# A change to a kernel

A Trainium2 kernel in Tile. Each change is traced through the code before it is run; then its result is given, and at the end why.

## The inputs

From the reference program:

~~~python
D_MODEL = 1024
BATCH = 1
SEQ = 256
DEPTH = 2
CHUNK = 64
Q_BLOCK = 128
HEAD_DIM = 64
MEM_LEN = 256
MEM_HEADS = 4
MEM_W = MEM_HEADS * HEAD_DIM
MIX_W = D_MODEL
BR_W = MIX_W - MEM_W
A_HEADS = BR_W // HEAD_DIM
B_HEADS = BR_W // (2 * HEAD_DIM)
LORA_W = 64
LORA_A = 64
N_A = DEPTH // 2
N_B = DEPTH - N_A
A_SHIFT = 3 * BR_W + LORA_W + LORA_A
A_IN = A_SHIFT + BR_W + 2 * MEM_W
B_IN = 2 * BR_W + 2 * MEM_W
NORM_EPS = 1e-6
LNX_EPS = 64e-5
DEPTH_2 = 1
N_META = 16
D_FF = 2816
RET_HEADS = 4
RET_DK = 256
RET_DV = 512
RET_CHUNK = 128
ATT_HEADS = 8
ATT_DH = 128
IDX_HEADS = 8
IDX_DH = 64
TOPK_MAX = 256
DSA_QBLOCK = 32
ROPE_THETA = 10000.0
EPS = 1e-6
RET_QK = RET_HEADS * RET_DK
RET_V = RET_HEADS * RET_DV
ATT_W = ATT_HEADS * ATT_DH
IDX_Q = IDX_HEADS * IDX_DH
IN_SPLITS = (RET_QK, RET_QK, RET_V, RET_V, ATT_W, ATT_W, ATT_W, IDX_Q, IDX_DH, IDX_HEADS, D_MODEL, D_MODEL)
D_IN = sum(IN_SPLITS)
_drawn_inputs = setup_inputs
def setup_inputs(seed=0):
    out = dict(first_inputs(seed))
    for name, value in second_inputs(seed + 1).items():
        if name != "x":
            out[name + "_2"] = value
    return out
def setup_inputs(seed=0):
    import zlib
    import numpy as np
    out = dict(_drawn_inputs(seed))
    spreads = {}
    factors = {'mem_norm': 7.294,
     'b_lam_q1': 2.758,
     'b_lam_k1': 4.443,
     'ffn1_norm_2': 8.0,
     'mix_norm_2': 5.692,
     'ffn2_norm_2': 21.468,
     'final_norm_2': 8.295}
    for name, (base, spread) in spreads.items():
        noise = np.random.default_rng([zlib.crc32(name.encode()), seed]).standard_normal(out[name].shape)
        drawn = base * np.exp(spread * noise) if base else spread * noise
        out[name] = __import__('jax').numpy.asarray(drawn.astype(out[name].dtype))
    for name, factor in factors.items():
        out[name] = (out[name] * factor).astype(out[name].dtype)
    return out
~~~

## The kernel

This version passes the check below. Parts that the changes do not touch are left out, as marked.

~~~python
import math
from contextlib import ExitStack, nullcontext
from itertools import islice
import numpy as np
import concourse.bass as bass
import concourse.tile as tile
from concourse import mybir
F32 = mybir.dt.float32
F32R = mybir.dt.float32r
I32 = mybir.dt.int32
AF = mybir.ActivationFunctionType
ALU = mybir.AluOpType
AX = mybir.AxisListType
PSUM = bass.MemoryType.PSUM
D = 1024
S = 256
NM = 16
T = S + NM
KT = 8
BIG = 1.0e37
KAPPA = 0.5 * math.exp(-0.5)
LAM_INIT = 0.8 - 0.6 * math.exp(-0.3)
EPS = 1e-6
LNX_EPS = 64e-5
ADD, MUL, SUB, MAX, MIN = ALU.add, ALU.mult, ALU.subtract, ALU.max, ALU.min
PV_SPEC = [
    ("pre_norm", 16), ("post_norm", 16), ("mem_norm", 16), ("kv_norm", 8), ("mu", 19), ("w0", 6), ("a0", 6),
    ("k_k", 6), ("k_a", 6), ("r_k", 6), ("lnx_w", 6), ("lnx_b", 6), ("subln", 1), ("ffn1", 8), ("mix", 8),
    ("ffn2", 8), ("final", 8), ("lamq", 1), ("lamk", 1),
]
PV = {}
_o = 0
for _n, _w in PV_SPEC:
    PV[_n] = _o
    _o += _w
NPV = _o
RS = (0.2740662447456736, -1.1455030286913832, 1.3682845506009778, -1.824370273953474, 3.6487528783626475)
ENG = lambda nc: (nc.vector, nc.gpsimd)
ST = None
HI = (1000, 1000)
WN = [10, 0, 0, 0, 0]
PRE, PRE2 = (6,), ((7, "c"),)
MID = 4
KV3 = (0, 6, 1)
HP = (4, 2)
PX = ()
CAT = [0, 1, 2, 3, 6, 7, 4, 5]
def alibi_slopes(n):
    def pow2(m):
        start = 2.0 ** (-8.0 / m)
        return [start ** (i + 1) for i in range(m)]
    c = 2 ** int(math.floor(math.log2(n)))
    s = pow2(n) if c == n else pow2(c) + pow2(2 * c)[0::2][: n - c]
    return np.array(s, dtype=np.float32)
def make_consts():
    c = {}
    p = np.arange(128)
    f = np.float32
    c["ident"] = np.eye(128, dtype=f)
    t, s = p[:, None], p[None, :]
    m = np.zeros((128, 512), np.int32)
    m[:, 0:128] = (s // 16) < (t // 16)
    m[:, 128:256] = t <= s
    m[:, 256:384] = t < s
    m[:, 384:512] = t <= s
    c["maskA"] = m
    w = p % 32
    cc = np.arange(32)
    c["m32"] = ((cc[None, :] // 16 == w[:, None] // 16) & (cc[None, :] % 16 < w[:, None] % 16)).astype(f)
    c["blk"] = (p[:, None] // 16 == np.arange(8)[None, :]).astype(f)
    c["ind2"] = (p[:, None] // 64 == np.arange(2)[None, :]).astype(f)
    c["ind2T"] = (p[:, None] == p[None, :] // 64).astype(f)
    c["bones"] = (p[:, None] // 64 == p[None, :] // 64).astype(f)
    sl = alibi_slopes(6)
    pos = np.arange(256)
    ab = np.zeros((128, 6, 384), f)
    for h in range(6):
        for half in range(2):
            q = p[:, None] + 128 * half
            k = pos[None, : 128 * (half + 1)]
            b = -sl[h] * np.abs(q - k).astype(f) * f(8.0)
            b = np.where((k // 64) <= (q // 64), b, f(-BIG)).astype(f)
            if half == 0:
                ab[:, h, 0:128] = b
            else:
                ab[:, h, 128:384] = b
    c["alibi"] = ab.reshape(128, 6 * 384)
    at = np.arange(T, dtype=f)
    def rope(d):
        inv = (f(10000.0) ** (-np.arange(0, d, 2, dtype=f) / f(d))).astype(f)
        ang = (at[None, :] * inv[:, None]).astype(f)
        return np.cos(ang).astype(f), np.sin(ang).astype(f)
# ... lines 93 to 102 left out
        def dm(k0, nk, q0, nq):
            k = (k0 + np.arange(nk))[:, None]
            q = (q0 + np.arange(nq))[None, :]
            df = q - k
            return np.where(df >= 0, np.exp(np.float64(log_g[h]) * np.maximum(df, 0)), 0.0).astype(f)
# ... lines 108 to 116 left out
CONST_SHAPES = {k: v.shape for k, v in make_consts().items()}
def both(*streams):
    live = [[g, total, 0.0] for g, total in streams]
    while live:
        s = min(live, key=lambda s: s[2] / s[1])
        try:
            c = next(s[0])
        except StopIteration:
            live.remove(s)
            continue
        s[2] += c
        yield c
def chain(*gens):
    for g in gens:
        yield from g
def weave(*streams):
    for _ in both(*streams):
        pass
class Net:
    def __init__(self, ctx, tc, a, out, taps=None):
# ... lines 137 to 139 left out
        pool = lambda name, bufs=1, **k: ctx.enter_context(tc.tile_pool(name=name, bufs=bufs, **k))
# ... lines 141 to 149 left out
        self.pv = self.cp.tile([128, NPV], F32, name="pv")
        nc.scalar.dma_start(self.pv, a["pv"])
        self.ident = self.const("ident")
        self.ones = self.cp.tile([128, 128], F32, name="ones")
        nc.vector.memset(self.ones, 1.0)
        self.pick = self.cp.tile([128, 11], F32, name="pick")
        nc.gpsimd.memset(self.pick, 0.0)
        nc.gpsimd.memset(self.pick[:, 5:6], 1.0)
    def nm(self, s):
        self.n += 1
        return f"{s}_{self.n}"
    def const(self, name, pool=None, dt=F32):
        t = (pool or self.cp).tile([128, CONST_SHAPES[name][1]], dt, name="c_" + name, tag="c_" + name)
        self.nc.scalar.dma_start(t, self.a["c_" + name])
        return t
    def tap(self, name, ap):
        if name in self.taps:
            self.nc.sync.dma_start(self.taps[name], ap)
    def ps(self, name="ps", tag="g"):
        tag = tag if tag in self.banks else "g"
        return self.pg.tile([128, 512], F32, name=self.nm(name), tag=tag, bufs=self.banks[tag])
    def g(self, name, k):
        return self.pv[:, PV[name] + k: PV[name] + k + 1]
    def first(self, gen, offset=1000):
        while True:
            with self.tc.high_priority(offset=offset):
                try:
                    c = next(gen)
                except StopIteration:
                    return
            yield c
    def wraw(self, src, kn, m):
        raw = self.wps[0].tile([128, 8, 128], F32, name=self.nm("wraw"), tag="wraw", bufs=4)
        self.nc.sync.dma_start(raw[:, :kn, :m], src)
        return raw
    def wload(self, src, kn, m):
# ... lines 186 to 191 left out
        hi = self.wps[i].tile([128, 8, 128], F32R, name=self.nm("whi"), tag=f"whi{i}")
        lo = self.wps[i].tile([128, 8, 128], F32R, name=self.nm("wlo"), tag=f"wlo{i}")
        nc.scalar.copy(hi[:, :kn, :m], raw[:, :kn, :m])
        hold = self.hold[1] if self.hold and self.nw > self.hold[0] else None
        with self.tc.issue_after(hold) if hold else nullcontext():
            nc.vector.tensor_sub(lo[:, :kn, :m], raw[:, :kn, :m], hi[:, :kn, :m].bitcast(F32))
        return hi, lo
    def proj(self, w, j, x, c0=0, c1=S, m=128, ks=None, tag=None):
        nc = self.nc
        src = self.a[w]
        first, last = ks or (0, src.shape[2])
        K = last - first
        ps = self.ps("pmm", tag) if tag else self.pm.tile([128, 512], F32, name=self.nm("pmm"), tag="mm")
        o = ps[:m, 0:c1 - c0]
        n = -(-K // 8)
        base, ext = divmod(K, n)
        k0, done = first, 0
        for i in range(n):
            kn = base + (1 if i < ext else 0)
            hi, lo = self.wload(src[j, :, k0:k0 + kn, :], kn, m)
            for k in range(kn):
# ... lines 213 to 219 left out
    def split(self, pool, x, n, tag, scale=None, lotag=None):
        nc = self.nc
        hi = pool.tile([128, n], F32R, name=self.nm(tag + "h"), tag=tag + "h", bufs=1)
        lo = pool.tile([128, n], F32R, name=self.nm(tag + "l"), tag=lotag or tag + "l", bufs=1)
        if scale is None:
            nc.scalar.copy(hi, x)
            nc.vector.tensor_sub(lo, x, hi[:].bitcast(F32))
        else:
            nc.scalar.activation(hi, x, AF.Copy, scale=scale)
            nc.vector.scalar_tensor_tensor(lo, x, scale, hi[:].bitcast(F32), MUL, SUB)
        return hi, lo
    def mm(self, out, lhsT, rhs, start=True, stop=True):
        return self.nc.tensor.matmul(out, lhsT, rhs, start=start, stop=stop)
    def warm(self, n, after=None, tag="g"):
        if n:
            ps = self.ps("warm", tag)
            with self.tc.issue_after(after.ins) if after else nullcontext():
                for _ in range(n):
                    self.mm(ps[:, 0:128], self.ones, self.ones)
    def rsqrt(self, x, shape, tag):
        nc = self.nc
        p, n = shape
        mk = lambda s, dt=F32: self.sp.tile([128, n], dt, name=self.nm(tag + s), tag=f"rsq{s}{n}")[:p]
# ... lines 243 to 247 left out
        if n <= 4:
            for c in range(n):
                nc.vector.tensor_scalar(d[:, c:c + 1], t[:, c:c + 1], x[:, c:c + 1], -1.0, MUL, ADD)
        else:
            nc.vector.tensor_mul(t, t, x)
            nc.vector.tensor_scalar(d, t, -1.0, None, ADD)
# ... lines 254 to 259 left out
    def toks(self, n):
        return [(i, t0, min(128, n - t0)) for i, t0 in enumerate(range(0, n, 128))]
    def sums(self, acc, k, x, n, last=KT - 1, tag=None, eng=None):
        nc = self.nc
        if tag is None and k == 0:
            sq = self.tp.tile([128, T], F32, name=self.nm("acc"), tag="acc", bufs=1)[:, :n]
        else:
            sq = self.tp.tile([128, T], F32, name=self.nm("sq"), tag="sq")[:, :n]
# ... lines 268 to 275 left out
        elif k in (0, last):
            acc.append(sq)
        else:
            (eng or nc.vector).tensor_add(acc[0], sq, acc[0])
    def rms(self, acc, n, d=D, tag="rn"):
        nc, tt = self.nc, self.toks(n)
        if len(acc) == 1:
            ps = acc[0]
        else:
            ps = self.ps("pst")
            for i, t0, tn in tt:
                for q in range(2):
                    self.pst = self.mm(ps[:tn, 2 * i:2 * i + 1], acc[q][:, t0:t0 + tn], self.ones[:, 0:1], q == 0, q == 1)
        xs = self.sp.tile([128, len(tt)], F32, name=self.nm("xs"), tag="xs%d" % len(tt))
# ... lines 290 to 294 left out
    def spread(self, rs, n, hold=None):
        nc = self.nc
        dg = self.tp.tile([128, T], F32, name=self.nm("dg"), tag="dg", bufs=1)
        ps = self.ps()
        for i, t0, tn in self.toks(n):
            r = nc.vector.tensor_scalar(dg[:tn, t0:t0 + tn], self.ident[:tn, :tn], rs[:tn, i:i + 1], None, MUL)
            if hold is not None:
                self.hold = (self.nw + hold, r.ins)
            self.mm(ps[:, t0:t0 + tn], self.ones[:tn, :], dg[:tn, t0:t0 + tn])
        return ps[:, :n]
    def row(self, rs, n, tag, pool=None, hold=None):
        t = (pool or self.hp).tile([128, T], F32, name=self.nm(tag), tag=tag)[:, :n]
        self.nc.scalar.copy(t, self.spread(rs, n, hold))
        return t
    def gained(self, pool, k, x, g, n, tag, at=None):
        nc = self.nc
        if at:
            hi, lo = at(k)
        else:
            hi = pool.tile([128, n], F32R, name=self.nm(tag + "h"), tag=f"{tag}{k}h", bufs=1)
            lo = pool.tile([128, n], F32R, name=self.nm(tag + "l"), tag=f"{tag}{k}l", bufs=1)
        nc.scalar.activation(hi, x, AF.Copy, scale=g)
        nc.vector.scalar_tensor_tensor(lo, x, g, hi[:, :].bitcast(F32), MUL, SUB)
        return hi, lo
    def next_norm(self, gname, g0, n, tag=None):
        r = self.h = dict(parts=[], acc=[], n=n)
        def after(k, sums=True):
            x = self.xt[k][:, T - n:T]
            r["parts"].append(self.gained(self.hp, k, x, self.g(gname, g0 + k), n, "h"))
            if sums:
                self.sums(r["acc"], k, x, n, tag=tag)
        self.after = after
    def normed(self, hold=None):
        n = self.h["n"]
        with self.tc.high_priority(offset=HI[0]):
            rs = self.rms(self.h["acc"], n)
            return self.h["parts"], rs, self.row(rs, n, "hrow", hold=hold)
    def transpose(self, out, in_):
        p = in_.shape[0]
        b = in_.base_partition() if hasattr(in_, "base_partition") else 0
        self.nc.tensor.transpose(out, in_, self.ident[b:b + p, b:b + p])
    def gate(self, pool, ps, row, tag, bufs=1):
        nc = self.nc
        n = ps.shape[1]
        x = self.tp.tile([128, S], F32, name=self.nm("gx"), tag="gx")[:, :n]
        nc.vector.tensor_mul(x, ps, row)
        th = self.tp.tile([128, S], F32, name=self.nm("th"), tag="th")[:, :n]
        nc.scalar.activation(th, x, AF.Tanh, scale=0.5)
        sg = pool.tile([128, n], F32, name=self.nm(tag), tag=tag, bufs=bufs)
        nc.vector.scalar_tensor_tensor(sg, th, 1.0, x, ADD, MUL)
        return sg
    def mem_load(self, mp, k, what):
        t = mp.tile([128, S], F32, name=self.nm("mem"), tag="mem", bufs=3)
        self.nc.sync.dma_start(t, self.a["memT"][:, k, :])
        return t
    def mem_kv(self, l, pool, mp, kv, tag=None, at=None):
        nc = self.nc
        mk, xs = [], []
        for k in range(KT):
            x = self.mem_load(mp, k, "g")
            g = self.g("mem_norm", 8 * l + k)
            mk.append(self.gained(mp, k, x, g, S, "m", at))
            if l == 0:
                self.sums(xs, k, x, S, eng=ENG(nc)[1])
            yield 0.1
        if l == 0:
            self.mem_rs = self.rms(xs, S)
            self.mem_row = self.row(self.mem_rs, S, "mrow", mp)
            yield 1.0
        kF = kv["k"] = []
        for j in range(2):
            ps = self.proj(f"w_mem_kv{l}", j, mk, tag=tag)
            t = pool.tile([128, S], F32, name=self.nm("mkF"), tag=f"mkF{l}{j}")
            nc.vector.tensor_mul(t, ps, self.mem_row)
            kF.append(t)
            yield 2.6
        vT = kv["v"] = [pool.tile([128, 256], F32, name=self.nm("mvT"), tag=f"mvT{l}{i}") for i in range(2)]
        for j in range(2):
            ps = self.proj(f"w_mem_kv{l}", 2 + j, mk, tag=tag)
            t = self.tp.tile([128, S], F32, name=self.nm("mvF"), tag="gx")
            nc.scalar.copy(t, ps)
            pt = self.ps("pmv")
            for i in range(2):
                self.transpose(pt[:, 128 * i:128 * i + 128], t[:, 128 * i:128 * i + 128])
            for i in range(2):
                nc.scalar.activation(vT[i][:, 128 * j:128 * j + 128], pt[:, 128 * i:128 * i + 128], AF.Copy,
                                     scale=self.mem_rs[:, i:i + 1])
            yield 3.0
    def mem_attn(self, q, kv, gate, pool, res, tmp, tag="mcat"):
        nc = self.nc
        kF, vT = kv["k"], kv["v"]
        for j in range(2):
            es = {}
            for half in range(2):
                t0 = 128 * half
                mx = self.sp.tile([128, 2], F32, name=self.nm("mx"), tag="mx")
                sm = self.sp.tile([128, 2], F32, name=self.nm("sm"), tag="smx")
                pss = [self.ps("pms", "a"), self.ps("pms", "a")]
                for e in range(2):
                    pr = slice(64 * e, 64 * e + 64)
                    self.mm(pss[e][:, 0:256], q[j][pr, t0:t0 + 128], kF[j][pr, :])
                    nc.vector.tensor_reduce(mx[:, e:e + 1], pss[e][:, 0:256], AX.X, MAX)
                nc.vector.tensor_scalar(mx, mx, -0.125, None, MUL)
                for e in range(2):
                    ex = es[half, e] = tmp(8 * j + 2 * half + e)
                    nc.scalar.activation(ex, pss[e][:, 0:256], AF.Exp, bias=mx[:, e:e + 1], scale=0.125,
                                         accum_out=sm[:, e:e + 1])
                nc.vector.reciprocal(sm, sm)
                for e in range(2):
                    nc.vector.tensor_scalar(es[half, e], es[half, e], sm[:, e:e + 1], None, MUL)
                yield 0.9
            pTs = []
            for e in range(2):
                pt = self.ps("pmt", "b")
                for i in range(2):
                    for half in range(2):
                        self.transpose(pt[:, 256 * i + 128 * half:256 * i + 128 * half + 128],
                                       es[half, e][:, 128 * i:128 * i + 128])
                for i in range(2):
                    pT = tmp(8 * j + 4 + 2 * e + i)
                    (nc.vector.tensor_copy if i else nc.scalar.copy)(pT, pt[:, 256 * i:256 * i + 256])
                    pTs.append(pT)
                yield 0.9
            po = self.ps("pmo", "b")
            for e in range(2):
                h = 2 * j + e
                for i in range(2):
                    self.mm(po[64 * e:64 * e + 64, 0:256], vT[i][:, 64 * h:64 * h + 64], pTs[2 * e + i], i == 0, i == 1)
            y = self.tp.tile([128, S], F32, name=self.nm("ym"), tag="th")
            nc.vector.tensor_mul(y, po[:, 0:256], gate[j])
            res[6 + j] = self.split(pool, y, S, f"{tag}{6 + j}", scale=0.5)
            yield 1.8
    def out_start(self, l, cat, ks, nj):
        ys = self.ys = []
        for j in range(nj):
            y = self.hp.tile([128, S], F32, name=self.nm("yo"), tag=f"h{j}l")
            self.nc.scalar.copy(y, self.proj(f"w_out{l}", j, [cat[k] for k in CAT[:ks]], ks=(0, ks)))
            ys.append(y)
            yield 0.32 * ks
    def out_proj(self, l, cat, ks, mid=()):
# ... lines 435 to 437 left out
        for j in range(KT):
            ps = self.proj(f"w_out{l}", j, [cat[k] for k in CAT], ks=(ks if j < nj else 0, KT))
            if j < nj:
                nc.vector.tensor_add(ys[j], ps, ys[j])
            else:
                ys.append(self.hp.tile([128, S], F32, name=self.nm("yo"), tag=f"h{j}l"))
                nc.scalar.copy(ys[j], ps)
            self.sums(acc, j, ys[j], S)
        with self.tc.high_priority(offset=HI[1]):
            b = self.spread(self.rms(acc, S), S, HP[l])
        for _ in mid:
            pass
        for k in range(KT):
            t = self.tp.tile([128, S], F32, name=self.nm("pn"), tag="pn", bufs=2)
            nc.vector.scalar_tensor_tensor(t, ys[k], self.g("post_norm", 8 * l + k), b, MUL, MUL)
            (nc.vector if k in PX else nc.gpsimd).tensor_add(self.xr[k], t, self.xr[k])
            self.after(k)
    def pool(self, es, name, side="left", space=None):
        kw = dict(space=space) if space else dict(side=side)
        return es.enter_context(self.tc.tile_pool(name=name, bufs=1, reuse_waits="tile", **kw))
    def layer0(self, kvs):
        nc = self.nc
        with ExitStack() as es:
            lp = self.pool(es, "l0")
            mk = self.maker(lp)
            core, prep, memp = ExitStack(), ExitStack(), ExitStack()
            p2 = self.pool(prep, "l0p", "right")
            hn = self.h["parts"]
            bsum = [mk(f"bv{j}", [128, S]) for j in range(6)]
            catf = [mk(f"Y{g}", [128, 2, 4, 64]) for g in range(3)]
            p1 = self.pool(core, "l0c")
            st = self._rwkv_setup(self.maker(p1), self.maker(p2), hn)
            row = st["row"]
            gate, qm, gm, cat = {}, [], [], {}
            def gates(js):
                for j in js:
                    gate[j] = self.gate(lp, self.proj("a_w_in", 19 + j, hn), row, f"gate{j}")
                    yield 2.6
            def memq():
                for j in range(2):
                    t = mk(f"qm{j}", [128, S])
                    nc.vector.tensor_mul(t, self.proj("a_w_in", 25 + j, hn), row)
                    qm.append(t)
                    yield 2.6
                for j in range(2):
                    gm.append(self.gate(lp, self.proj("a_w_in", 27 + j, hn), row, f"gm{j}"))
                    yield 2.6
            def join(g):
                for j in (2 * g, 2 * g + 1):
                    pt = self.ps("pyt")
                    for hf in range(2):
                        self.transpose(pt[:, 128 * hf:128 * hf + 128],
                                       catf[g][:, hf, 2 * (j % 2):2 * (j % 2) + 2, :].rearrange("p a b -> p (a b)"))
                    y = self.tp.tile([128, S], F32, name=self.nm("yb"), tag="pn")
                    nc.vector.scalar_tensor_tensor(y, pt[:, 0:S], self.g("lnx_w", j), bsum[j], MUL, ADD)
                    nc.vector.scalar_tensor_tensor(y, y, self.g("lnx_b", j), gate[j], ADD, MUL)
                    hi = mk(f"bv{j}", [128, S], F32R)
                    lo = mk(f"gate{j}", [128, S], F32R)
                    nc.scalar.activation(hi, y, AF.Copy, scale=0.5)
                    nc.vector.scalar_tensor_tensor(lo, y, 0.5, hi[:].bitcast(F32), MUL, SUB)
                    cat[j] = (hi, lo)
                    yield 0.5
            R = [{"Y": catf[g]} for g in range(3)]
            prep_ = lambda g: self._rwkv_prep(st, g, bsum, R[g])
            sub = lambda g: self._rwkv_sub(st, g, R[g])
            keys = lambda g, h: self._rwkv_keys(st, g, h, R[g])
            pre = lambda g, h: self._rwkv_pre(st, g, h, R[g])
            solve = lambda g, h: self.first(self._rwkv_solve(st, g, h, R[g]))
            norm = lambda g: self._rwkv_norm(st, R[g])
            kp = lambda g, h: chain(keys(g, h), pre(g, h))
            ksp = lambda g: chain(keys(g, 0), sub(g), pre(g, 0))
            weave((prep_(0), 24))
            weave((chain(keys(0, 0), sub(0)), 10), (prep_(1), 24))
            weave((chain(pre(0, 0), both((solve(0, 0), 6), (kp(0, 1), 8)), solve(0, 1), norm(0)), 24), (sub(1), 6),
                  (prep_(2), 24))
            prep.close()
            kvp = self.pool(kvs, "kv", "right")
            mp = self.pool(memp, "memp", "right")
            self.kv = [{}, {}]
            old = ["bt0", "bt1", "kt0", "kt1", "vT0", "vT1", "btT", "ktT"]
            def at(k):
                if k < 2:
                    t = p1.tile([128, 2, S], F32R, name=self.nm("m"), tag=f"ar{k}", bufs=3)
                    return t[:, 0, :], t[:, 1, :]
                if k < 6:
                    return [p1.tile([128, S], F32R, name=self.nm("m"), tag=old[2 * k - 4 + i], bufs=3) for i in range(2)]
                return [mp.tile([128, S], F32R, name=self.nm("m"), tag=f"m{2 * k + i}") for i in range(2)]
            kv0 = self.mem_kv(0, kvp, mp, self.kv[0], at=at)
            attn = self.mem_attn(qm, self.kv[0], gm, mp, cat, lambda n: p1.tile(
                [128, S], F32, name=self.nm("mtmp"), tag=old[n % 8], bufs=3))
            weave((chain(keys(1, 0), pre(1, 0), both((solve(1, 0), 6), (kp(1, 1), 8))), 24), (sub(2), 6),
                  (chain(gates((0, 1, 2)), join(0), gates((3, 4, 5))), 18))
            weave((chain(solve(1, 1), norm(1)), 7), (chain(keys(2, 0), pre(2, 0)), 14),
                  (chain(memq(), kv0), 24))
            weave((chain(both((solve(2, 0), 6), (kp(2, 1), 8)), join(1)), 14), (attn, 12))
            weave((self.first(chain(solve(2, 1), norm(2), join(2))), 8), (attn, 10))
            weave((self.out_start(0, cat, 4, 8), 20))
            core.close()
            self.wps = self.wps + [self.pool(es, "weights1")]
            kv1 = self.mem_kv(1, kvp, self.pool(es, "memp1"), self.kv[1], "c")
            for _ in range(KT):
                next(kv1)
            self.next_norm("kv_norm", 0, S, "w")
            self.out_proj(0, cat, 4, islice(kv1, MID))
            hk = self.h["parts"]
            self.kvps = {j: self.proj("w_kv", j, hk) for j in KV3}
            self.hk = self.normed(0)
            weave((kv1, 10))
            memp.close()
    def maker(self, pool):
        return lambda tag, shape, dt=F32, bufs=1: pool.tile(shape, dt, name=self.nm(tag), tag=tag, bufs=bufs)
    def psc(self, name="psc"):
        return self.ps(name, "c")
    def _rwkv_setup(self, mk, mk2, hn):
        nc = self.nc
        p2c = dict(ind2=2, ind2T=128, bones=128)
        c = {}
        for n, w in p2c.items():
            c[n] = mk2("c_" + n, [128, w])
            nc.scalar.dma_start(c[n], self.a["c_" + n])
        for n, w, dt in (("maskA", 512, I32), ("m32", 32, F32), ("blk", 8, F32)):
            c[n] = mk("c_" + n, [128, w], dt)
            nc.scalar.dma_start(c[n], self.a["c_" + n])
        half_pv = mk2("halfpv", [128, 24])
        for i, nme in enumerate(("w0", "a0", "k_a")):
            nc.vector.tensor_scalar(half_pv[:, 6 * i:6 * i + 6], self.pv[:, PV[nme]:PV[nme] + 6], 0.5, None, MUL)
        nc.vector.tensor_scalar(half_pv[:, 18:24], half_pv[:, 12:18], -1.0, 1.0, MUL, ADD)
        MKT = []
        for h in range(8):
            t = mk(f"MK{h}", [128, 512])
            nc.gpsimd.memset(t, 0.0)
            MKT.append(t)
        S1 = mk("S1", [128, 2, 128])
        nc.gpsimd.memset(S1, 0.0)
        st = dict(c=c, half_pv=half_pv, MKT=MKT, nmk=0, S1=S1, hn=hn, mk=mk, mk2=mk2)
        ps = self.proj("a_w_in", 18, hn)
        st["ps"] = {j: self.proj("a_w_in", j, hn, tag="c") for j in PRE}
        for k in range(KT):
            self.sums(self.h["acc"], k, self.xr[k], S, eng=ENG(nc)[0])
        rs = self.rms(self.h["acc"], S)
        with self.tc.issue_after(self.pst.ins):
            st["ps"].update({j: self.proj("a_w_in", j, hn, tag=t) for j, t in PRE2})
        st["row"] = self.row(rs, S, "hrow", hold=ST)
# ... lines 581 to 584 left out
        st.update(wdad=wdad, tw=tw)
        return st
    def _shifted(self, st, jt, dst, ps=None):
        nc, mk = self.nc, st["mk2"]
        if ps is None:
            ps = st["ps"].pop(jt, None) or self.proj("a_w_in", jt, st["hn"])
        z = mk("shz", [128, S + 1], bufs=2)
        nc.gpsimd.memset(z[:, 0:1], 0.0)
        nc.vector.tensor_mul(z[:, 1:S + 1], ps, st["row"])
        d = mk("shd", [128, S])
        nc.gpsimd.tensor_sub(d, z[:, 0:S], z[:, 1:S + 1])
        nc.vector.scalar_tensor_tensor(dst, d, self.g("mu", jt), z[:, 1:S + 1], MUL, ADD)
    def _rwkv_prep(self, st, g, bsum, R=None):
        nc = self.nc
        mk, mk2 = st["mk"], st["mk2"]
        c, half_pv = st["c"], st["half_pv"]
        v3 = lambda t: t[:].rearrange("p (h t) -> p h t", h=2)
        fx = mk("fx", [128, 4], bufs=3)
        vT = [mk(f"vT{i}", [128, 256], bufs=3) for i in range(2)]
        btT, ktT = mk("btT", [128, 256], bufs=3), mk("ktT", [128, 256], bufs=3)
        AR = [mk(f"ar{jj}", [128, 2, 2, 128], bufs=3) for jj in range(2)]
        bt = [mk(f"bt{jj}", [128, 2, 128], bufs=3) for jj in range(2)]
        kt = [mk(f"kt{jj}", [128, 2, 128], bufs=3) for jj in range(2)]
        R.update(AR=AR, bt=bt, kt=kt, vT=vT, btT=btT, ktT=ktT, fx=fx)
# ... lines 609 to 611 left out
        nc.scalar.dma_start(w2a2[64:128, :], self.a["a_a2"][:, gs])
        kF, ta, lx, li, kp = ([mk2(f"{n}{jj}", sh) for jj in range(2)] for n, sh in (
            ("kF", [128, S]), ("ta", [128, S]), ("lx", [128, 2, 130]), ("li", [128, 2, 128]), ("kp", [128, S])))
        pst = self.ps("pkn")
        for jj in range(2):
            j = 2 * g + jj
            self._shifted(st, 6 + j, kF[jj])
            sq = self.tp.tile([128, T], F32, name=self.nm("sq"), tag="sq")[:, :S]
# ... lines 620 to 623 left out
        xs = self.sp.tile([128, 8], F32, name=self.nm("xk"), tag="xk", bufs=2)
        nc.vector.tensor_scalar(xs, pst[:, 0:8], 1e-12, None, MAX)
        rk = self.rsqrt(xs[:], (128, 8), "rk")
        for jj in range(2):
# ... lines 628 to 631 left out
            th = self.tp.tile([128, S], F32, name=self.nm("thw"), tag="th")
# ... lines 633 to 638 left out
            bm = self.sp.tile([128, 2, 2], F32, name=self.nm("bm"), tag="bm")
# ... lines 640 to 653 left out
        for jj in range(2):
# ... lines 655 to 669 left out
            nc.vector.tensor_scalar(t1, ta[jj], half_pv[:, 12 + j:13 + j], half_pv[:, 18 + j:19 + j], MUL, ADD)
            nc.gpsimd.tensor_mul(kp[jj], t1, kF[jj])
            nc.vector.tensor_mul(kt[jj], v3(kp[jj]), li[jj])
            yield 1.0
        for jj in range(2):
# ... lines 675 to 678 left out
            bs = mk2("ka", [128, S])
            nc.gpsimd.tensor_mul(bs, rF, kp[jj])
            bj = mk2("bj", [128, 128])
            nc.scalar.activation(bj, c["bones"], AF.Copy, scale=self.g("r_k", j))
# ... lines 683 to 698 left out
    def _rwkv_sub(self, st, g, R):
        nc = self.nc
        mk, c = st["mk"], st["c"]
        AR, bt = R["AR"], R["bt"]
        pcs = [self.psc("pdg0"), self.psc("pdg1")]
        for e in range(2):
            pr = slice(64 * e, 64 * e + 64)
            for half in range(2):
                for jj in range(2):
                    a = half * 2 + jj
                    for q in range(4):
                        tq = slice(32 * q, 32 * q + 32)
                        self.mm(pcs[e][tq, 32 * a:32 * a + 32], AR[jj][pr, half, 0, tq], bt[jj][pr, half, tq])
        cm = mk("ysq", [128, 8, 64])[:].rearrange("p a b -> p (a b)")[:, 0:256].rearrange("p (a s) -> p a s", a=8)
        for e in range(2):
            nc.vector.tensor_mul(cm.rearrange("p (a e) s -> p e a s", e=2)[:, e],
                                 pcs[e][:, 0:128].rearrange("p (a s) -> p a s", a=4),
                                 c["m32"][:, None, :].to_broadcast([128, 4, 32]))
        yield 3.0
        cd = mk("X", [128, 16, 32])
        nc.gpsimd.memset(cd, 0.0)
        nc.vector.tensor_add(cd[:, :, 0:8].rearrange("p s h -> p h s"), cm[:, :, 0:16], cm[:, :, 16:32])
        ct = mk("ct", [128, 512])
        nc.vector.transpose(ct, cd[:].rearrange("p a b -> p (a b)"))
        ctv = ct[:].rearrange("p (a b c) -> p a b c", a=16, b=2)
        X = mk("X", [128, 16, 2, 16])
        Xf = X[:].rearrange("p a b c -> p (a b c)")
        nc.gpsimd.memset(Xf, 0.0)
        for b in range(2):
            nc.gpsimd.memset(Xf[:, 16 * b:16 * b + 33 * 15 + 1:33], 1.0)
        for i in range(15):
            n = 15 - i
            tm = mk("tm", [128, 128])[:, 0:n * 2 * (i + 1)].rearrange("p (i b s) -> p i b s", i=n, b=2)
            av = ctv[:, i, :, i + 1:16].rearrange("p b i -> p i b")[:, :, :, None].to_broadcast([128, n, 2, i + 1])
            xv = X[:, i:i + 1, :, 0:i + 1].to_broadcast([128, n, 2, i + 1])
            nc.vector.tensor_mul(tm, av, xv)
            nc.vector.tensor_add(X[:, i + 1:16, :, 0:i + 1], X[:, i + 1:16, :, 0:i + 1], tm)
            if i % 5 == 4:
                yield 1.5
        xt = mk("xt", [128, 512], bufs=2)
        nc.vector.transpose(xt, Xf)
        R["xt"] = xt[:].rearrange("p (t h) -> p t h", t=16)
        yield 0.5
    def _rwkv_keys(self, st, g, half, R):
        nc, c = self.nc, st["c"]
        AR, bt, kt = R["AR"], R["bt"], R["kt"]
        MK = R["MK", half] = []
        for i in range(4):
            jj, pr = i // 2, slice(64 * (i % 2), 64 * (i % 2) + 64)
            ps = self.psc("pA")
            self.mm(ps[:, 0:128], AR[jj][pr, half, 0, :], bt[jj][pr, half, :])
            self.mm(ps[:, 128:256], bt[jj][pr, half, :], AR[jj][pr, half, 1, :])
            self.mm(ps[:, 256:512], kt[jj][pr, half, :], AR[jj][pr, half, :, :])
            m = st["MKT"][st["nmk"] % 8]
            st["nmk"] += 1
            nc.vector.copy_predicated(m, c["maskA"], ps)
            MK.append(m)
            yield 0.9
    def _rwkv_pre(self, st, g, half, R):
        nc, mk, c = self.nc, st["mk"], st["c"]
        h_ = lambda t, i: t[:, 128 * i:128 * i + 128]
        MK = R["MK", half]
        DT = mk("DT", [128, 4, 8, 16], bufs=2)
        nc.vector.tensor_mul(DT, R["xt"][:, :, 4 * half:4 * half + 4].rearrange("p t h -> p h t")[:, :, None, :]
                             .to_broadcast([128, 4, 8, 16]),
                             c["blk"][:, None, :, None].to_broadcast([128, 4, 8, 16]))
        dt = [DT[:, i, :, :].rearrange("p a b -> p (a b)") for i in range(4)]
        def four(tag, f, bufs):
            ps = self.psc("pL")
            for i in range(4):
                self.mm(h_(ps, i), *f(i))
            t = mk(tag, [128, 512], bufs=bufs)
            nc.scalar.copy(t, ps)
            return [h_(t, i) for i in range(4)]
        l = four("Ln", lambda i: (dt[i], MK[i][:, 0:128]), 2)
        yield 0.9
        lt = four("Lt", lambda i: (MK[i][:, 0:128], dt[i]), 2)
        yield 0.9
        l2 = four("Ln", lambda i: (lt[i], l[i]), 2)
        yield 0.9
        lt2 = four("LLt", lambda i: (l[i], lt[i]), 2)
        yield 0.9
        lt4 = four("LLLL", lambda i: (l2[i], lt2[i]), 2)
        yield 0.9
        R["F", half] = (dt, lt4, lt2, lt)
    def psw(self, name):
        return self.ps(name, "w")
    def _rwkv_solve(self, st, g, half, R):
        nc, mk, S1 = self.nc, st["mk"], st["S1"]
        o_ = lambda ps, i: ps[:, 64 * i:64 * i + 64]
        AR, btT, ktT, fx, Y = R["AR"], R["btT"], R["ktT"], R["fx"], R["Y"]
        MK, vt = R["MK", half], R["vT"][half]
        ps = self.psw("pX")
        for i in range(4):
            if half and i % 2 == 0:
                self.mm(ps[:, 64 * i:64 * i + 128], AR[i // 2][:, half, 0, :], S1[:, i // 2, :], True, False)
            self.mm(o_(ps, i), MK[i][:, 256:384], o_(vt, i), half == 0, half == 0 or i % 2 == 1)
        W = mk("W1", [128, 256])
        nc.scalar.copy(W, ps[:, 0:256])
        yield 0.9
        for s in range(4):
            ps = self.psw("pW")
            for i in range(4):
                self.mm(o_(ps, i), R["F", half][s][i], o_(W, i))
            W2 = mk(f"W{s % 2}", [128, 256])
            if s == 0:
                nc.scalar.copy(W2, ps[:, 0:256])
            else:
                nc.vector.tensor_add(W2, W, ps[:, 0:256])
            W = W2
            yield 0.7
        if half == 0:
            ps = self.psw("pS")
            for i in range(4):
                p0 = 64 * (i % 2)
                o = ps[p0:p0 + 64, 64 * (i // 2):64 * (i // 2) + 64]
                self.mm(o, o_(btT, i), o_(W, i), True, False)
                self.mm(o, o_(ktT, i), o_(vt, i), False, True)
            for e in range(2):
                pr = slice(64 * e, 64 * e + 64)
                nc.vector.tensor_mul(S1[pr, :, pr], ps[pr, 0:128].rearrange("p (j v) -> p j v", j=2),
                                     fx[pr, 0:2, None].to_broadcast([64, 2, 64]))
        ps = self.psw("pY")
        for i in range(4):
            if half and i % 2 == 0:
                self.mm(ps[:, 64 * i:64 * i + 128], AR[i // 2][:, half, 1, :], S1[:, i // 2, :], True, False)
            self.mm(o_(ps, i), MK[i][:, 128:256], o_(W, i), half == 0, False)
            self.mm(o_(ps, i), MK[i][:, 384:512], o_(vt, i), False, half == 0 or i % 2 == 1)
        nc.scalar.copy(Y[:, half].rearrange("p a b -> p (a b)"), ps[:, 0:256])
        yield 1.5
    def _rwkv_norm(self, st, R):
        nc, mk, Y = self.nc, st["mk"], R["Y"]
        Yh = Y[:].rearrange("p a b c -> p (a b) c")
        mean = self.sp.tile([128, 8], F32, name=self.nm("mean"), tag="mean", bufs=2)
        nc.vector.tensor_reduce(mean, Yh, AX.X, ADD)
        nc.vector.tensor_scalar(mean, mean, -1.0 / 64, None, MUL)
        nc.vector.tensor_add(Yh, Yh, mean[:, :, None].to_broadcast([128, 8, 64]))
        ysq = mk("ysq", [128, 8, 64])
        nc.scalar.activation(ysq, Yh, AF.Square)
        var = self.sp.tile([128, 8], F32, name=self.nm("var"), tag="var", bufs=2)
        nc.vector.tensor_reduce(var, ysq, AX.X, ADD)
        nc.vector.tensor_scalar(var, var, 1.0 / 64, LNX_EPS, MUL, ADD)
        rs = self.rsqrt(var[:], (128, 8), "rv")
        nc.vector.tensor_mul(Yh, Yh, rs[:, :, None].to_broadcast([128, 8, 64]))
        yield 0.1
    def layer1(self):
        with ExitStack() as es:
            cat = self._layer1(self.pool(es, "l1"))
            self.next_norm("ffn1", 0, T)
            self.out_proj(1, cat, 6)
    def _layer1(self, lp):
# ... lines 850 to 855 left out
        def parts(ks):
            for k in ks:
                hn.append(self.gained(lp, k, self.xr[k], self.g("pre_norm", 8 + k), S, "m"))
        pr = self.sp.tile([128, 4], F32, name=self.nm("lam"), tag="lam", bufs=1)
# ... lines 860 to 863 left out
        nlam = self.sp.tile([128, 4], F32, name=self.nm("nlam"), tag="nlam", bufs=1)
# ... lines 865 to 869 left out
        O = [mk(f"bO{i}", [128, 6, 128]) for i in range(2)]
        osq = self.sp.tile([128, 12], F32, name=self.nm("osq"), tag="osq", bufs=1)
        def kvp(j):
            return self.kvps[j] if j in self.kvps else self.proj("w_kv", j, hk)
        def kv(j):
            t = mk(f"bk{j}", [128, S])
# ... lines 876 to 887 left out
        def query(j):
            t = mk(f"bq{j}", [128, S])
            nc.vector.tensor_mul(t, self.proj("b_w_in", j, hn), row)
            qF.append(t)
            yield 2.6
        def attend(h):
            at = []
            pss = [self.ps("pbs", "a") for c in range(2)]
            for half in range(2):
                nk = 128 * (half + 1)
                bias = alibi[:, 384 * h + 128 * half:384 * h + 128 * half + nk]
                nmx = self.sp.tile([128, 2], F32, name=self.nm("nmx"), tag="nmx")
                sm = self.sp.tile([128, 2], F32, name=self.nm("smb"), tag="smb")
# ... lines 901 to 932 left out
        def heads(hs):
            for h in hs:
                if h < 5:
                    yield from query(h + 1)
                if h < 4:
                    yield from kv(h + 2)
                yield from self.first(attend(h))
                if h in (2, 4, 5):
                    with self.tc.high_priority(offset=1000):
                        scales(*{2: (0, 3), 4: (3, 5), 5: (5, 6)}[h])
        def scales(h0, h1):
            n = 2 * (h1 - h0)
            xs = self.sp.tile([128, n], F32, name=self.nm("xo"), tag=f"xo{n}", bufs=1)
            nc.vector.tensor_scalar(xs, osq[:, 2 * h0:2 * h1], 1.0 / 128, EPS, MUL, ADD)
            r = self.rsqrt(xs[:], (128, n), "ro")
            nc.vector.tensor_scalar(r, r, 0.5 * (1.0 - LAM_INIT), None, MUL)
            for h in range(h0, h1):
                ro[h] = r[:, 2 * (h - h0):2 * (h - h0) + 2]
        def join(j):
            pt = self.ps("pby", "b")
            for half in range(2):
                o = mk("on", [128, 128], bufs=2)
                nc.vector.tensor_scalar(o, O[half][:, j, :], ro[j][:, half:half + 1], None, MUL)
                self.transpose(pt[:, 128 * half:128 * half + 128], o)
            y = mk("yb", [128, S], bufs=2)
            nc.vector.scalar_tensor_tensor(y, pt[:, 0:S], self.g("subln", 0), gate[j], MUL, MUL)
            cat[j] = self.split(lp, y, S, f"bcat{j}")
            yield 0.5
        def gates(js):
            for j in js:
                gate[j] = self.gate(lp, self.proj("b_w_in", 6 + j, hn), row, f"bgate{j}")
                yield 2.6
        def memq():
            for j in range(2):
                t = mk(f"bqm{j}", [128, S])
                nc.vector.tensor_mul(t, self.proj("b_w_in", 12 + j, hn), row)
                qm.append(t)
                yield 2.6
            for j in range(2):
                gm.append(self.gate(lp, self.proj("b_w_in", 14 + j, hn), row, f"bgm{j}"))
                yield 2.6
        for h in range(2):
            weave((kv(h), 6))
            parts(range(4 * h, 4 * h + 4))
        weave((query(0), 3))
        weave((heads(range(6)), 57),
              (chain(memq(), self.first(self.mem_attn(qm, self.kv[1], gm, lp, cat, lambda n: lp.tile(
                  [128, S], F32, name=self.nm("mtmp"), tag=f"mtmp{n % 8}")))), 30))
        for j in range(0, 6, 2):
            weave((gates((j, j + 1)), 5))
            weave((self.first(chain(join(j), join(j + 1))), 1))
        weave((self.out_start(1, cat, 6, 4), 1))
        return cat
    def ffn(self, n, c0, wg, wu, wd, nxt):
# ... lines 987 to 989 left out
        with self.tc.tile_pool(name=self.nm("ffn"), bufs=1, reuse_waits="tile") as fp:
# ... lines 991 to 1005 left out
            if nxt:
                self.next_norm(*nxt)
            else:
                self.final_norm()
            for j in range(KT):
# ... lines 1011 to 1014 left out
    def rope_pair(self, p1, p2, cols, rt, o1, o2):
        nc = self.nc
        n = p1.shape[1]
        c, s = rt[:, cols], rt[:, T + cols.start:T + cols.stop]
        t = [self.mt.tile([128, T], F32, name=self.nm("rt"), tag=f"rt{i}", bufs=2)[:, :n] for i in range(2)]
        nc.vector.tensor_mul(t[0], p1, c)
        nc.vector.tensor_mul(t[1], p2, s)
        nc.vector.tensor_sub(o1, t[0], t[1])
        t = [self.mt.tile([128, T], F32, name=self.nm("rt"), tag=f"rt{i}", bufs=2)[:, :n] for i in range(2)]
        nc.vector.tensor_mul(t[0], p2, c)
        nc.vector.tensor_mul(t[1], p1, s)
        nc.vector.tensor_add(o2, t[0], t[1])
    def rope_in(self, ps, cols, rt, base, hd, out):
# ... lines 1028 to 1031 left out
        t = self.mt.tile([128, T], F32, name=self.nm("rt"), tag="rt0", bufs=2)[:, :n]
        u = self.mt.tile([128, T], F32, name=self.nm("rt"), tag="rt1", bufs=2)[:, :n]
# ... lines 1034 to 1039 left out
    def mixer(self):
        with ExitStack() as es:
            pool = lambda name: es.enter_context(self.tc.tile_pool(name=name, bufs=1, reuse_waits="tile"))
            self._mixer(pool)
    def _mixer(self, pool):
# ... lines 1045 to 1050 left out
        def tables(ii):
            for i in ii:
                nc.vector.tensor_mul(rt[:, T * i:T * i + T], rt[:, T * i:T * i + T], row)
# ... lines 1054 to 1056 left out
        W = dict(rq=0, rk=8, rv=16, rg=32, aq=48, ak=56, av=64, iq=72, gr=76, ga=84)
        def pj(nm, j, cols):
            return self.proj("w_in", W[nm] + j, hn, cols.start, cols.stop)
        yr = []
        KQ = ((0, 128, 16, 0, 256), (128, 128, 128, 256, 144), (256, 16, 256, 400, 16))
        with self.tc.tile_pool(name="ret", bufs=1, reuse_waits="tile") as rp:
# ... lines 1063 to 1105 left out
            def ret_gate(h, ys):
                for vj in range(4):
                    j = 4 * h + vj
                    sg = self.gate(mp, pj("rg", j, real), rrow, "rsg", bufs=2)
                    t = mr("ryg", [128, S], bufs=2)
                    nc.vector.tensor_mul(t, ys[vj], sg)
                    yr.append(self.split(mp, t, S, f"yr{j}", scale=0.5))
# ... lines 1113 to 1129 left out
        pt = self.ps("piw")
# ... lines 1131 to 1139 left out
        for half in range(2):
# ... lines 1141 to 1143 left out
            for h in range(8):
# ... lines 1145 to 1148 left out
                nc.scalar.activation(r, ps[:, 0:nk], AF.Relu)
                prev = adm[:, a0:a0 + nk] if h == 0 else sc[(h - 1) % 2]
                nc.vector.scalar_tensor_tensor(sc[h % 2], r, iwT[:, 8 * half + h:8 * half + h + 1], prev, MUL, ADD)
            s0 = sc[1]
            wk = [mka(f"wk{half}{i}", [128, nk]) for i in range(2)]
            cur = s0
            for r in range(8):
                m8 = self.sp.tile([128, 8], F32, name=self.nm("m8"), tag="m8")
# ... lines 1157 to 1164 left out
        AK = ((0, 16), (16, 128), (144, 128))
# ... lines 1166 to 1182 left out
        def attend(h, akF, aqF):
            es_ = []
            for half in range(2):
# ... lines 1186 to 1188 left out
                nmx = self.sp.tile([128, 1], F32, name=self.nm("nmx"), tag="anm")
                sm = self.sp.tile([128, 1], F32, name=self.nm("asm"), tag="asm")
# ... lines 1191 to 1214 left out
        def sig(nme, j):
            x = self.tp.tile([128, S], F32, name=self.nm("gx"), tag="gx")
            nc.vector.tensor_mul(x, pj(nme, j, real), rrow)
            t = self.tp.tile([128, S], F32, name=self.nm("gt"), tag="th")
            nc.scalar.activation(t, x, AF.Tanh, scale=0.5)
            return t
        def ret_out(j):
            t = mk(f"m{j}", [128, S])
            g = sig("gr", j)
            nc.vector.scalar_tensor_tensor(t, g, 1.0, self.proj("w_ret", j, yr), ADD, MUL)
            m1.append(t)
# ... lines 1226 to 1241 left out
    def final_norm(self):
# ... lines 1243 to 1245 left out
        self.fo = [fp.tile([128, D], F32, name=f"fo{i}") for i in range(2)]
        def after(k):
            t = fp.tile([128, S], F32, name=f"fx{k}", tag="fx", bufs=2)
            nc.scalar.activation(t, self.xr[k], AF.Copy, scale=self.g("final", k))
            self.sums(self.facc, k, self.xr[k], S)
            ps = self.ps("pf")
            for half in range(2):
                self.transpose(ps[:, 128 * half:128 * half + 128], t[:, 128 * half:128 * half + 128])
            for half in range(2):
                (nc.vector.tensor_copy if half else nc.scalar.copy)(
                    self.fo[half][:, 128 * k:128 * k + 128], ps[:, 128 * half:128 * half + 128])
        self.after = after
    def finish(self):
        nc = self.nc
        rs = self.rms(self.facc, S)
        for half in range(2):
            for c in range(2):
                o = self.fo[half][:, 512 * c:512 * c + 512]
                if c:
                    nc.scalar.activation(o, o, AF.Copy, scale=rs[:, half:half + 1])
                else:
                    nc.vector.tensor_scalar(o, o, rs[:, half:half + 1], None, MUL)
                (nc.scalar if c else nc.sync).dma_start(
                    self.out[0, 128 * half:128 * half + 128, 512 * c:512 * c + 512], o)
    def run(self, upto=99):
        nc = self.nc
        kvs = ExitStack()
        self.wps, self.nw = [self.pool(self.ctx, "weights")] * 2, 0
        warm = self.sp.tile([128, 1], F32, name="warm", bufs=1)
        nc.scalar.activation(warm, self.ones[:, 0:1], AF.Tanh)
        self.early = [self.wload(self.a["a_w_in"][18], 8, 128)]
        self.xt = []
        for k in range(0, KT, 2):
            t = self.rp.tile([128, 2, T], F32, name=f"x{k}", tag=f"x{k}")
            self.xt += [t[:, i, :] for i in range(2)]
            nc.sync.dma_start(t, self.a["xT"][:, k:k + 2, :])
        self.xr = [t[:, NM:T] for t in self.xt]
        self.next_norm("pre_norm", 0, S)
        for k in range(KT):
            self.after(k, False)
        with ExitStack() as es:
            self.pg, self.banks = self.pool(es, "ps0", space=PSUM), dict(g=2, c=2, w=1)
            self.warm(WN[0], tag="w")
            self.layer0(kvs)
        self.wps = self.wps[:2] + [self.pool(self.ctx, "weights2")]
        if upto >= 1:
            with ExitStack() as es:
                self.pg, self.banks = self.pool(es, "ps1", space=PSUM), dict(g=1, a=2, b=2)
                self.layer1()
        kvs.close()
        self.pg, self.banks = self.pool(self.ctx, "ps2", space=PSUM), dict(g=5)
        tabs = ExitStack()
        self.tabp = self.pool(tabs, "tabs", "right")
        if upto >= 2:
            self.ffn(T, 0, "w_g1", "w_u1", "w_d1", ("mix", 0, T))
        if upto >= 3:
            self.mixer()
        tabs.close()
        if upto >= 4:
            self.ffn(S, NM, "w_g2", "w_u2", "w_d2", None)
        if upto >= 5:
            self.finish()
        for k in range(KT):
            self.tap(f"x{k}", self.xt[k])
def pack_w(w, m=128):
    K, M = w.shape
    return np.ascontiguousarray(w.reshape(K // 128, 128, M // m, m).transpose(2, 1, 0, 3))
def pack_f(v):
    return np.asarray(v, np.float32).reshape(-1, 128).T
# ... lines 1315 to 1350 left out
def body(tc, a, out, taps=None, upto=99):
    with ExitStack() as ctx:
        Net(ctx, tc, a, out, taps).run(upto)
def kernel(**inputs):
    import concourse.bacc as _bacc
# ... lines 1356 to 1360 left out
    for name, v in layout(inputs).items():
        arrays[f"in_{name}"] = v
        args[name] = nc.dram_tensor(f"in_{name}", v.shape, _mybir.dt.from_np(v.dtype), kind="ExternalInput").ap()
    out = nc.dram_tensor("out_0", (1, S, D), F32, kind="ExternalOutput").ap()
# ... lines 1365 to 1369 left out
~~~

## The check

Each version is built for the chip and then run in the instruction-level simulator with its race detector on. The run must end, and the outputs must be finite and agree with the reference within bounds. A version can fail by a data race, a semaphore race, a deadlock, NaN or inf, wrong values, a read of memory that it has not written, or a refusal by the build. The simulator fills memory that was never written with NaN and refuses most reads of bytes that still belong to an earlier tile. Tile gives a tile its slot at its first write; tiles of one tag take their slots in the order in which the code first writes them, while other ready work may be reordered; a deadlock over slots is found when the kernel is built.

## Change 1, to the kernel above

~~~diff
--- before.py
+++ after.py
@@ -40,6 +40,7 @@
 HI = (1000, 1000)
 WN = [10, 0, 0, 0, 0]
 PRE, PRE2 = (6,), ((7, "c"),)
+FF = (1000, 1000)
 MID = 4
 KV3 = (0, 6, 1)
 HP = (4, 2)
@@ -484,7 +485,7 @@
                     yield 2.6
             def join(g):
                 for j in (2 * g, 2 * g + 1):
-                    pt = self.ps("pyt")
+                    pt = self.ps("pyt", "c")
                     for hf in range(2):
                         self.transpose(pt[:, 128 * hf:128 * hf + 128],
                                        catf[g][:, hf, 2 * (j % 2):2 * (j % 2) + 2, :].rearrange("p a b -> p (a b)"))
@@ -502,14 +503,19 @@
             sub = lambda g: self._rwkv_sub(st, g, R[g])
             keys = lambda g, h: self._rwkv_keys(st, g, h, R[g])
             pre = lambda g, h: self._rwkv_pre(st, g, h, R[g])
-            solve = lambda g, h: self.first(self._rwkv_solve(st, g, h, R[g]))
+            solve = lambda g, h: self._rwkv_solve(st, g, h, R[g])
             norm = lambda g: self._rwkv_norm(st, R[g])
             kp = lambda g, h: chain(keys(g, h), pre(g, h))
             ksp = lambda g: chain(keys(g, 0), sub(g), pre(g, 0))
-            weave((prep_(0), 24))
-            weave((chain(keys(0, 0), sub(0)), 10), (prep_(1), 24))
-            weave((chain(pre(0, 0), both((solve(0, 0), 6), (kp(0, 1), 8)), solve(0, 1), norm(0)), 24), (sub(1), 6),
-                  (prep_(2), 24))
+            run = lambda *gens: weave((chain(*gens), 1))
+            F1, F2 = FF
+            f1 = lambda g: self.first(g, F1) if F1 else g
+            f2 = lambda g: self.first(g, F2) if F2 else g
+            grp = lambda g: chain(keys(g, 0), keys(g, 1), f1(sub(g)), f2(chain(
+                both((pre(g, 0), 1), (pre(g, 1), 1)), solve(g, 0), solve(g, 1), norm(g))))
+            run(prep_(0), prep_(1), gates((0, 1)), prep_(2))
+            run(grp(0), gates((2, 3)))
+            run(grp(1), join(0), gates((4, 5)))
             prep.close()
             kvp = self.pool(kvs, "kv", "right")
             mp = self.pool(memp, "memp", "right")
@@ -525,12 +531,8 @@
             kv0 = self.mem_kv(0, kvp, mp, self.kv[0], at=at)
             attn = self.mem_attn(qm, self.kv[0], gm, mp, cat, lambda n: p1.tile(
                 [128, S], F32, name=self.nm("mtmp"), tag=old[n % 8], bufs=3))
-            weave((chain(keys(1, 0), pre(1, 0), both((solve(1, 0), 6), (kp(1, 1), 8))), 24), (sub(2), 6),
-                  (chain(gates((0, 1, 2)), join(0), gates((3, 4, 5))), 18))
-            weave((chain(solve(1, 1), norm(1)), 7), (chain(keys(2, 0), pre(2, 0)), 14),
-                  (chain(memq(), kv0), 24))
-            weave((chain(both((solve(2, 0), 6), (kp(2, 1), 8)), join(1)), 14), (attn, 12))
-            weave((self.first(chain(solve(2, 1), norm(2), join(2))), 8), (attn, 10))
+            run(grp(2), join(1), join(2))
+            run(memq(), kv0, attn)
             weave((self.out_start(0, cat, 4, 8), 20))
             core.close()
             self.wps = self.wps + [self.pool(es, "weights1")]
~~~

### Trace

1. The hunks, in order.
 - `FF = (1000, 1000)` is a new module constant holding two priority offsets.
 - `join` takes its `pyt` tile from PSUM tag `c` (2 banks) instead of `g` (2 banks).
 - `solve` loses its `self.first` wrapper. `run`, `f1`, `f2` and `grp` are new. Three weaves become `run(prep_(0), prep_(1), gates((0, 1)), prep_(2))`, `run(grp(0), gates((2, 3)))` and `run(grp(1), join(0), gates((4, 5)))`. The tags touched include `Ln`, `Lt`, `LLt`, `LLLL`, `DT`, `xt`, `W0`/`W1` and the MK tiles, plus PSUM `c` and `w`.
 - The later weaves become `run(grp(2), join(1), join(2))` and `run(memq(), kv0, attn)`, touching the `ar*` and `old` tags and `gate{j}`.

2. New names. `run = lambda *gens: weave((chain(*gens), 1))` gives `both` a single stream with total 1, so `s[2] / s[1]` is defined and the generators run strictly in sequence. `first(self, gen, offset=1000)` accepts the second argument in `self.first(g, F1)`. `gates`, `memq` and `join` are defined above their uses. Each name resolves.

3. Does the prep order break anything? `vT`, `btT`, `ktT`, `ar`, `bt`, `kt` and `fx` have `bufs=3`, one generation per g, so three preps fit before any solve. The `c` banks filled early by `PRE` and `PRE2` are popped in `_shifted` through `st["ps"].pop(jt, None)`; prep 0 uses jt 6 and 7, and it runs first. Part of `_rwkv_prep` is left out, but `prep_(0)` ran alone before as well. Nothing printed fails here.

4. The MK tiles. `st["MKT"][st["nmk"] % 8]`: `keys(0,0)` takes 0 to 3 and `keys(0,1)` takes 4 to 7. `keys(1,0)` returns to 0 to 3 only after `solve(0,1)` in code, and these are ordinary tiles, so the later `copy_predicated` is a tracked write after read. The mask is the same on each trip, so the zeros outside it survive. Closed by `nmk` advancing by exactly 8 per group.

5. `sub` now follows both `keys`. It writes `pdg0` and `pdg1`, both `c` banks, and both are read by the `tensor_mul` into `cm`. `xt` has `bufs=2`, and `R["xt"]` is read by the two `DT` builds of the same group before the next group's `sub`. `cd` and `X` share one slot of tag `X`; `cd` is last read by `nc.vector.transpose(ct, ...)`, which precedes the first write of `X`. That frees the slot in time.

6. Next is `both((pre(g, 0), 1), (pre(g, 1), 1))`. Both totals are 1 and every yield is 0.9. `min` picks the first stream on a tie, so the streams alternate one `four` at a time:
 - trip 1: pre0 `l`, then pre1 `l` (tag `Ln`);
 - trip 2: pre0 `lt`, then pre1 `lt` (tag `Lt`);
 - trip 3: pre0 `l2`, then pre1 `l2` (tag `Ln` again);
 - trip 4: pre0 `lt2`, then pre1 `lt2` (tag `LLt`);
 - last trip: pre0 `lt4`, then pre1 `lt4` (tag `LLLL`).
 `DT` takes its two slots on trip 1, which fits `bufs=2`.

7. Slots of `Ln`, with `bufs=2`. pre0 `l` takes slot 0 and pre1 `l` takes slot 1. The third tile is pre0 `l2`, whose first write is `nc.scalar.copy(t, ps)`. It needs one of the first two released. Who reads pre0 `l`? `l2 = four("Ln", lambda i: (lt[i], l[i]), 2)` does, and so does `lt2 = four("LLt", lambda i: (l[i], lt[i]), 2)`. Its release therefore waits for the pre0 `lt2` matmuls, which come later in code. Likewise pre1 `l` is released only after the pre1 `lt2` matmuls. In the earlier version one `pre` finished before the other began, so `l` and `l2` of a single half filled the two slots.

8. Is that alone a deadlock? `lt2` takes `l` and `lt` as operands, not `l2`, so the tensor engine could run `lt2` first and free `l`. The question becomes whether `lt2` can obtain its PSUM tile.

9. Slots of `c`, from `dict(g=2, c=2, w=1)`: two banks. Each `four` takes `ps = self.psc("pL")` and frees it after the scalar copy that reads it. Order of first writes in this stretch:
 - 1, 2: `l` of pre0 and pre1, copied to `Ln` slots 0 and 1, banks freed;
 - 3, 4: `lt` of pre0 and pre1, copied to the two `Lt` slots, banks freed;
 - 5: pre0 `l2`, bank A, its copy waiting for an `Ln` slot;
 - 6: pre1 `l2`, operands `lt` and `l` of pre1 ready, bank B, its copy waiting for an `Ln` slot behind 5;
 - 7: pre0 `lt2`, which needs a third bank.
 Tiles of one tag are first written in code order, so 7 cannot overtake 6.

10. The cycle: the pre0 `lt2` matmuls wait for bank A or B. Bank A waits for the copy into pre0 `l2`. That copy waits for an `Ln` slot, whose earliest release is pre0 `l`, and pre0 `l` waits for the pre0 `lt2` matmuls. Bank B waits for the copy into pre1 `l2`, which is fourth in `Ln`, behind pre0 `l2`. No member can move first.

11. Can priority or other work break it? `f2` puts the whole chain at a single offset, and priority does not create a bank. No other holder of `c` helps: the earlier ones, such as `pdg0`, `pdg1` and the `pA` tiles, are freed, and the others, such as `join`'s `pyt`, come later. `Lt` has two slots for its two tiles and is not the constraint. No read of `Ln` is optional.

12. Remaining places. `join(0)`, `join(1)` and `join(2)` use gates 0–1, 2–3 and 4–5, each produced earlier in code. `hi` in `bv{j}` and `lo` in `gate{j}` follow the last reads of `bsum[j]` and `gate[j]`. `memq` fills `qm` and `gm` before `attn` is advanced, and `kv0` fills `self.kv[0]` first. The `at` tiles for `k < 6` come fourth in `bufs=3` tags, after group 0 has finished. `S1` is written in half 0 and read in half 1 of the same group, and the solves now run in that order. No further fault here.

13. Weighing: the only fault found is the cycle between the two `Ln` slots and the two `c` banks, met first in `grp(0)` and independent of timing, since code order within each tag fixes it. A slot deadlock is found while the kernel is built, before any value is computed. The forecast is a deadlock.

Verdict before the run: it deadlocks (chance of passing: 4 in 100).

### Result

The version deadlocked.

~~~text
DeadlockException: Deadlock detected!
Tile m_711_2892 (needed by I-2893, InstActivation from kernel.py::317) is waiting for a slot of tag 'ar0' of pool 'l0c' (bufs=3); all of that tag's slots are held by ar0_174_679, ar0_289_1141, ar0_81_353.
Tile m_714_2899 (needed by I-2900, InstActivation from kernel.py::317) is waiting for a slot of tag 'ar1' of pool 'l0c' (bufs=3); all of that tag's slots are held by ar1_175_680, ar1_290_1142, ar1_82_354.
Tile mem_728_2932 (needed by I-2933, InstDMACopy from kernel.py::349) is waiting for a slot of tag 'mem' of pool 'memp' (bufs=3); all of that tag's slots are held by mem_710_2890, mem_713_2897, mem_724_2923.
Tile m_725_2925 (needed by I-2927, InstActivation from kernel.py::317) is waiting for a slot of tag 'vT0' of pool 'l0c' (bufs=3); all of that tag's slots are held by vT0_170_675, vT0_285_1137, vT0_77_349.
Tile whi_764_3060 (needed by I-3062, InstTensorCopy from kernel.py::195) is waiting for a slot of tag 'whi1' of pool 'weights' (bufs=1); all of that tag's slots are held by whi_752_2992.
Tile whi_770_3098 (needed by I-3100, InstTensorCopy from kernel.py::195) is waiting for a slot of tag 'whi0' of pool 'weights' (bufs=1); all of that tag's slots are held by whi_757_3025.
Tile wraw_830_3299 (needed by I-3300, InstDMACopy from kernel.py::184) is waiting for a slot of tag 'wraw' of pool 'weights' (bufs=4); all of that tag's slots are held by wraw_763_3058, wraw_769_3096, wraw_820_3257, wraw_825_3278.
Tile X_495_2017 (needed by I-2018, InstMemset from kernel.py::728) is waiting for a slot of tag 'X' of pool 'l0c' (bufs=1); all of that tag's slots are held by X_493_2012.
Tile pL_429_1703 (needed by I-1704, InstMatmult from kernel.py::233) is waiting for a slot of tag 'c' of pool 'ps0' (bufs=2); all of that tag's slots are held by pL_425_1689, pL_427_1696.
[cut]
~~~

## Trying a fix

Steps 7 to 10 found it: pL_425 and pL_427 are the two l2 banks, and pL_429 is lt2 of pre0. Both l tiles keep Ln until lt2 reads them. Issuing lt2 before l2 makes every needed read precede the blocked copies, without extra memory. The message is cut.

~~~diff
--- before.py
+++ after.py
@@ -777,7 +777,7 @@
         lt = four("Lt", lambda i: (MK[i][:, 0:128], dt[i]), 2)
         yield 0.9
+        lt2 = four("LLt", lambda i: (l[i], lt[i]), 2)
+        yield 0.9
         l2 = four("Ln", lambda i: (lt[i], l[i]), 2)
-        yield 0.9
-        lt2 = four("LLt", lambda i: (l[i], lt[i]), 2)
         yield 0.9
         lt4 = four("LLLL", lambda i: (l2[i], lt2[i]), 2)
~~~

The third Ln copy now waits only for matmuls of lt2 and l2 that stand before it; the fourth does likewise. LLt has one slot per half, released by earlier solves, and lt4 still follows both operands. Values, tile counts and space are unchanged. The waits on X, ar0, vT0, mem and the weights look like consequences. The risk is a later fault hidden by the cut message or left-out prep lines. Chance of passing: 87 in 100.

The patched version passed the check.

The run confirms that ordering `lt2` before `l2` removes the deadlock and that no later fault of the change stops the check; the patched version was not run on a chip. The patch cures the fault for the check. The matmuls, the tile counts and the interleaving of the two halves stay, so nothing of the change is given up. No printed line shows another place to mend.

## Why change 1 failed

The rule comes from the check's text: first writes keep code order within a tag, so in straight code like this kernel's, with no Tile `If` or loop, slot waits cannot close a cycle when, for every one of them, each use that releases the slot stands earlier in the code. One wait that breaks this can also block waits that keep it: the copy into pre0 `l2` waits for `lt2` matmuls that stand later, and the bank wait of pre0 `lt2` hangs although the copies that release the banks stand earlier. Before the change, one `pre` ended before the next began. Its `l` and `l2` had the two `Ln` slots, and the `c` bank that `l2` left free let `lt2` run and release `l`.

On a chip. The build stops while the instructions are being ordered, so no program exists and nothing reaches a chip.

The trace in hindsight. Steps 7, 9 and 10 hold and decided the case. Step 8 asked the right question, whether `lt2` can obtain a bank, and the wait for tag `c` answered it. The patched version answers it too: it keeps the alternation of step 6 and both slot counts, changes only the order of two `four` calls, and passes. The `Ln` half of the cycle rests on the code, since no `Ln` line is printed. Step 3 rested partly on the left-out lines of `_rwkv_prep`. The patched version keeps the prep order, the MK reuse and the joins of steps 3, 4 and 12, so those closings held in the simulator.

To carry over. When two generators that share a rotating tag are newly interleaved, count the tiles of that tag still needed by later instructions against its `bufs`, and check whether the releasing instruction can still get a PSUM bank while the blocked copies hold theirs. Moving the releasing read ahead of the blocked write can cure such a cycle without more slots.
